# A change to a kernel

A Trainium2 kernel in raw Bass. Each change is traced through the code before it is run; then its result is given, and at the end why.

## The inputs

From the reference program:

~~~python
D_MODEL = 1024
BATCH = 1
SEQ = 256
DEPTH = 2
N_META = 16
BLOCK = 128
SSD_HEADS = 8
SSD_HEAD_DIM = 64
SSD_D = SSD_HEADS * SSD_HEAD_DIM
SSD_GROUPS = 2
SSD_STATE = 64
SSD_CONV = 4
SSD_CONV_DIM = SSD_D + 2 * SSD_GROUPS * SSD_STATE
FOX_HEADS = 4
FOX_HEAD_DIM = 64
FOX_D = FOX_HEADS * FOX_HEAD_DIM
MLA_HEADS = 4
MLA_Q_LORA = 256
MLA_KV_LORA = 128
MLA_NOPE = 64
MLA_ROPE = 32
MLA_V = 64
MLA_D = MLA_HEADS * MLA_V
ROPE_THETA = 10000.0
D_MIX = SSD_D + FOX_D + MLA_D
IN_SIZES = [SSD_D, SSD_CONV_DIM, SSD_HEADS,
            FOX_D, FOX_D, FOX_D, FOX_HEADS,
            MLA_Q_LORA, MLA_KV_LORA, MLA_ROPE]
N_IN = sum(IN_SIZES)
IN_SPLITS = [int(s) for s in np.cumsum(IN_SIZES)[:-1]]
D_FF = 2816
ALPHA = (2 * DEPTH) ** 0.25
BETA = (8 * DEPTH) ** -0.25
EPS = 1e-5
POOL_WIDTH = D_MODEL // 4
FOURIER_WIDTH = D_MODEL // 4
ATTN_WIDTH = D_MODEL // 2
POOL_WINDOWS = (2, 4, 8, 16)
N_POOL_GROUPS = len(POOL_WINDOWS)
POOL_GROUP_DIM = POOL_WIDTH // N_POOL_GROUPS
def setup_inputs(seed=0):
    out = dict(first_inputs(seed))
    for name, value in second_inputs(seed + 1).items():
        if name != "x":
            out[name + "_2"] = value
    return out
def setup_inputs(seed=0):
    import zlib
    import numpy as np
    out = dict(_drawn_inputs(seed))
    spreads = {}
    factors = {'conv_b': 3.887,
     'd_skip': 8.0,
     'ssd_norm_g': 5.646,
     'mla_q_norm_g': 8.0,
     'mla_kv_norm_g': 8.0,
     'lam_k1_2': 5.152,
     'lam_k2_2': 8.0}
    for name, (base, spread) in spreads.items():
        noise = np.random.default_rng([zlib.crc32(name.encode()), seed]).standard_normal(out[name].shape)
        drawn = base * np.exp(spread * noise) if base else spread * noise
        out[name] = __import__('jax').numpy.asarray(drawn.astype(out[name].dtype))
    for name, factor in factors.items():
        out[name] = (out[name] * factor).astype(out[name].dtype)
    return out
~~~

## The kernel

This version passes the check below. Parts that the changes do not touch are left out, as marked.

~~~python
from contextlib import ExitStack
import numpy as np
import concourse.bass as bass
from concourse import mybir
F32 = mybir.dt.float32
F32R = mybir.dt.float32r
ALU = mybir.AluOpType
ACT = mybir.ActivationFunctionType
AX_X = mybir.AxisListType.X
P = 128
D = 1024
KD = D // P
DEPTH = 2
SEQ = 256
N_META = 16
T1 = SEQ + N_META
T2 = SEQ
# ... lines 18 to 26 left out
IN1, IN2, OUTB = 20, 16, 8
UP_PAIRS, DOWN_PAIRS = NF, KD
FFN_PAIRS = UP_PAIRS + DOWN_PAIRS
# ... lines 30 to 37 stand in the diff
SSD_HEADS, FOX_HEADS, MLA_HEADS, HD, ROPE = 8, 4, 4, 64, 32
CONV = 4
LOG_EXP_SET = 6
# ... lines 41 to 73 left out
ATT_HEADS = 4
# ... lines 75 to 149 left out
        self.sem, self.per_layer, self.start = sem, per_layer, start
    def at(self, layer, n):
        return layer * self.per_layer + (n + self.start)
def build(nc, hidden0, w_up, w_down, w_in1, w_out1, w_in2, w_out2, prm1, prm2, consts, out):
    with ExitStack() as ctx:
        def sb(name, shape, dt=F32):
            return ctx.enter_context(nc.sbuf_tensor(name, shape, dt))
        def sem(name):
            return ctx.enter_context(nc.semaphore(name))
# ... lines 159 to 170 left out
        pj = sb("pj", [P, IN1, T1])
# ... lines 172 to 180 left out
        h_sum = sb("h_sum", [P, T1])
        sq_sum = sb("sq_sum", [P, T1])
# ... lines 183 to 191 left out
        ps = ctx.enter_context(nc.psum_tensor("ps", [P, 8, 512], F32))
# ... lines 193 to 203 left out
        def con(name, w=128, rows=slice(0, P)):
            return cst[rows, CC[name]:CC[name] + w]
# ... lines 206 to 252 left out
        mean_ready = sem("mean_ready")
# ... lines 254 to 261 left out
        plain_ready = sem("plain_ready")
        square_mean = sem("square_mean")
# ... lines 264 to 267 left out
        h_summed = sem("h_summed")
        sq_summed = sem("sq_summed")
        ln_sq = sem("ln_sq")
        rms_sq = sem("rms_sq")
        var_ready = sem("var_ready")
# ... lines 273 to 330 left out
        folded = signal("folded", 1)
# ... lines 332 to 349 left out
        t2_ready = signal("t2_ready", ATT_HEADS)
        at2_ready = signal("at2_ready", ATT_HEADS)
# ... lines 352 to 416 left out
        FFN_T, UP_T, DOWN_T = FFN_PAIRS // 2, UP_PAIRS // 2, DOWN_PAIRS // 2
        SEC1 = {"ffn1": 0, "in": FFN_T, "out": FFN_T + IN1 // 4, "ffn2": FFN_T + IN1 // 4 + OUTB // 4}
        SEC2 = {"ffn1": 0, "in": FFN_T, "out": FFN_T + IN2 // 4, "ffn2": FFN_T + IN2 // 4 + OUTB // 4}
# ... lines 420 to 425 left out
        IN_BANKS, PAIR_BANK, T_BANK = 3, 3, 5
# ... lines 427 to 432 left out
        block = ctx.enter_context(nc.Block())
        @block.sync
        def _(sp):
# ... lines 436 to 460 left out
            def load_part(k0, k1, landed):
                dst = raw[:, 0, 0:2 * W_NARROW].rearrange("p (u w) -> p u w", u=2)[:, :, k0 * P:k1 * P]
                src = w_up[0].rearrange("p (u w) -> p u w", u=2)[:, :, k0 * P:k1 * P]
                sp.dma_start(dst, src).then_inc(landed, 16)
# ... lines 465 to 477 left out
            for c, (k0, k1) in enumerate(OUT_PARTS):
                sp.wait_ge(out_ready, c + 1)
                sp.dma_start(out[:, k0:k1, :], pj[:, k0:k1, 0:T2]).then_inc(stored, 16)
            sp.wait_ge(stored, 16 * len(OUT_PARTS))
        @block.tensor
        def _(pe):
            mm = nc.tensor.matmul
            tr = nc.tensor.transpose
            def three(dst, j, cols, xa, xb, first, last):
# ... lines 487 to 496 stand in the diff
            def first_pair(turn, event, bank, T, xs=None, before={}, order=range(KD), ready=x_ready):
                xa, xb = xs or x_of(T)
                pe.wait_ge(lo_done, turn * 4 + 2)
                for n, k in enumerate(order):
                    if n in before:
                        before[n]()
                    pe.wait_ge(ready, event * KD + (n + 1))
                    for u in range(2):
                        c = u * W_NARROW + k * P
                        last = three(ps[:, bank + u, 0:T], 0, slice(c, c + P), xa[:, k, 0:T], xb[:, k, 0:T],
                                     n == 0, n == KD - 1)
                        if n == KD - 1:
                            last.then_inc(unit_used, 1)
            def opening_pair():
# ... lines 511 to 524 left out
                for k in range(HEAD, KD):
                    pe.wait_ge(x_ready, k + 1)
                    for u in range(2):
                        step(w_lo, x_hi, u, k)
                        step(w_hi, x_lo, u, k)
# ... lines 530 to 545 stand in the diff
                        pe.wait_ge(up_free, q * NF + f + (CREDIT - 1))
                        for u in range(2):
                            narrow_unit(turn0 + half * 2 + (1 + i // 2), j, u, ps[:, 2 * j + u, 0:T], T)
            def level_up(q, turn0, norm, T):
                N, xs = T + 2, (plain_hi, plain_lo)
                def unit(turn, j, u):
# ... lines 552 to 558 stand in the diff
                with pe.Fori(0, (UP_T - 1) // 2) as half:
                    for i in range(4):
                        f, j = half * 4 + (2 + i), i % 2
                        pe.wait_ge(up_free, q * NF + f + (CREDIT - 1))
                        for u in range(2):
                            unit(turn0 + half * 2 + (1 + i // 2), j, u)
            def crossing_up(q, turn0, event, norm, T):
# ... lines 566 to 572 stand in the diff
                pe.wait_ge(up_free, q * NF + (CREDIT + 1))
                first_pair(turn0 + 1, event, 0, T, None, {k + 2: lambda k=k: first_square(k) for k in range(KD - 2)})
                last_squares()
                pe.wait_ge(up_free, q * NF + (CREDIT + 2))
                for u in range(2):
                    narrow_unit(turn0 + 1, 1, u, ps[:, 2 + u, 0:T], T)
                with pe.Fori(2, UP_T) as it:
                    for j in range(2):
                        pe.wait_ge(up_free, q * NF + it * 2 + (j - 1 + CREDIT))
                        for u in range(2):
# ... lines 583 to 603 stand in the diff
                if k == KD - 1:
                    last.then_inc(var_ready, 1)
# ... lines 606 to 632 left out
            def mixer1(l, turn0, event):
                def block(i):
                    if i >= IN_BANKS:
                        pe.wait_ge(proj_scaled.sem, proj_scaled.at(l, i - IN_BANKS + 1))
                    narrow_unit(turn0 + i // 4, (i // 2) % 2, i % 2, ps[:, i % IN_BANKS, 0:N1], N1)
# ... lines 638 to 640 left out
                def latent_sums():
# ... lines 642 to 644 left out
                    mm(ps[:, 6, 0:T1], con("ones128"), lat_sq[:, 0, :], start=True, stop=True).then_inc(mla_ss.sem, 1)
# ... lines 646 to 679 left out
                def rotate_queries():
                    pe.wait_ge(kv_ready.sem, kv_ready.at(l, 1))
                    mm(ps[:, 5, 0:T1], con("rot"), qraw, start=True, stop=True).then_inc(qrot_done.sem, 1)
# ... lines 683 to 732 left out
                def att_s(pair):
# ... lines 734 to 743 left out
                    def dst(i, e):
# ... lines 745 to 766 left out
                def att_t(pair):
# ... lines 768 to 786 left out
                def att_o(pair):
# ... lines 788 to 808 left out
                    if Q_FIRST[l] == 0:
                        for o, p, hd in heads:
# ... lines 811 to 817 stand in the diff
                block(5)
                token_rows()
                block(6)
                up_queries()
                block(7)
                block(8)
                up_keys_values()
                block(9)
                block(10)
# ... lines 827 to 850 left out
                block(19)
                ssd_sums()
                att_t(3)
                fox_values(1)
                return {3: lambda: att_o(3)}
            def mixer2(l, turn0, event, norm):
                def block(i):
                    if i >= IN_BANKS:
                        pe.wait_ge(proj2_ready.sem, proj2_ready.at(l, i - IN_BANKS + 1))
# ... lines 860 to 865 stand in the diff
                            mm(ps[:, 5, at:at + P], fold[:, e, c, :], con(name), start=True, stop=True)
                    mm(ps[:, 6, 510:512], con("ccos"), pj[:, F0:F0 + 2, 0], start=True, stop=True).then_inc(pq_done.sem, 1)
                def token_sums():
                    pe.wait_ge(pq_ready.sem, pq_ready.at(l, 1))
                    for e, (name, bank) in enumerate((("cs", 6), ("ss", 7))):
                        for b in range(2):
                            last = mm(ps[:, bank, HALF * b:HALF * (b + 1)], pq[:, 2 * e + b, :], con(name, HALF),
                                      start=True, stop=True)
                    last.then_inc(uv_done.sem, 1)
                def fourier_out():
                    pe.wait_ge(f2_ready.sem, f2_ready.at(l, 1))
                    for b in range(2):
                        for k in range(2):
                            c = P2["fourw"] + 256 * k + P * b
                            last = mm(ps[:, 6, 256 * b:256 * b + T2], prm[:, c:c + P], y4[:, k, :],
                                      start=k == 0, stop=k == 1)
                    last.then_inc(f3_done.sem, 1)
                def pool_out():
                    pe.wait_ge(pm_ready.sem, pm_ready.at(l, 1))
                    for g in range(4):
                        c = P2["poolw"] + 64 * (g // 2)
                        last = mm(ps[head_rows(g), POOL_BANK, 256 * (g // 2):256 * (g // 2) + T2], prm[head_rows(g), c:c + 64],
                                  poolm[head_rows(g), g // 2, :], start=True, stop=True)
                    last.then_inc(py_done.sem, 1)
# ... lines 890 to 895 left out
                def value_tokens(pair, i):
                    n = V0 + 2 * pair
                    turn, j, bank = turn0 + n // 4, (n // 2) % 2, (n + i) % IN_BANKS
                    if pair == 0:
                        pe.wait_ge(proj2_ready.sem, proj2_ready.at(l, V0 - 2 + i))
                    elif i == 0:
                        pe.wait_ge(proj2_ready.sem, proj2_ready.at(l, V0))
# ... lines 903 to 906 left out
                    dst, t = ps[:, bank, 0:256], slice(P * i, P * i + P)
# ... lines 908 to 916 left out
                def att_s(hh):
                    pe.wait_ge(proj2_ready.sem, proj2_ready.at(l, K[hh] + 1))
                    if hh > 0:
                        pe.wait_ge(nm2_ready.sem, nm2_ready.at(l, 4 * hh))
                    for i in range(2):
                        for j in range(2):
                            last = mm(ps[:, S2_BANK + j, 256 * i:256 * i + T2], pj[head_rows(j), Q[hh], P * i:P * i + P],
                                      pj[head_rows(j), K[hh], 0:T2], start=True, stop=True)
                    last.then_inc(s2_ready.sem, 1)
                def att_t(hh):
                    pe.wait_ge(a2_ready.sem, a2_ready.at(l, hh + 1))
                    if hh > 0:
                        pe.wait_ge(at2_ready.sem, at2_ready.at(l, hh))
                    for i in range(2):
                        for k in range(2):
                            c = 256 * k + P * i
                            last = tr(ps[:, T2_BANK, c:c + P], attn[:, hh % 2, i, P * k:P * k + P], ident)
                    last.then_inc(t2_ready.sem, 1)
                def att_o(hh):
                    pe.wait_ge(at2_ready.sem, at2_ready.at(l, hh + 1))
                    pe.wait_ge(v_ready.sem, v_ready.at(l, 2 * (hh // 2) + 2))
                    if hh == 0:
                        pe.wait_ge(x_ready, (event + 1) * KD + 2)
                    if hh == 2:
                        pe.wait_ge(nm2_ready.sem, nm2_ready.at(l, 4 * ATT_HEADS))
                    dst = ps[:, O2_BANK[hh], 256 * (hh % 2):256 * (hh % 2) + T2]
# ... lines 943 to 945 left out
                def mean_squares(pair):
                    pe.wait_ge(v_ready.sem, v_ready.at(l, 4))
                    for hh in (2 * pair, 2 * pair + 1):
                        pe.wait_ge(o2_sq.sem, o2_sq.at(l, hh + 1))
                        last = mm(ps[:, SS2_BANK[pair], 256 * (hh % 2):256 * (hh % 2) + T2], con("ones128"), sqo[:, hh, :],
                                  start=True, stop=True)
                    last.then_inc(o2_ss.sem, 1)
                first_pair(turn0, event, 0, T2)
                rms_mean_square(norm)
                block(2)
                block(3)
                rstd_columns()
# ... lines 958 to 986 stand in the diff
            pe.nop().then_inc(unit_used, START)
            pe.wait_ge(ones_set, 1)
            for n in range(CLOCK_STEPS):
                mm(ps[:, 7, 0:T2], rstd[:, 0:P], rstd[:, 0:T2], start=True, stop=True)
            for l in range(DEPTH):
# ... lines 992 to 998 stand in the diff
                down(q, t0 + SEC1["ffn1"] + UP_T, r0, T1)
                pe.wait_ge(prm_in, l * 16 + 16)
                last_heads = mixer1(l, t0 + SEC1["in"], l * 2 + 1)
                out_proj(t0 + SEC1["out"], l * 2 + 2, r0 + 1, T, (x_hi, x_lo), OUT1_BANK, last_heads)
                level_up(q + 1, t0 + SEC1["ffn2"], r0 + 1, T)
                down(q + 1, t0 + SEC1["ffn2"] + UP_T, r0 + 2, T)
            for l in range(DEPTH):
                t0, q, e0, r0 = l * TURNS2 + BLOCK2_TURN, l * 2 + 2 * DEPTH, l * 4 + EVENT2, l * 3 + 3 * DEPTH
# ... lines 1007 to 1021 stand in the diff
            def hi_unit(j, u, width):
                c = slice(u * width, (u + 1) * width)
# ... lines 1024 to 1049 left out
            def up(q, turn0, T, crossing=False):
# ... lines 1051 to 1073 left out
            def square(norm, resid, m, T):
                act.wait_ge(resid_ready, resid * KD + (m + 1 + CREDIT))
                if isinstance(m, int):
                    dst, src = pj[:, KD + m, 0:T], h[:, m, T1 - T:T1]
                else:
                    dst, src = pj[:, bass.ds(m + KD, 1), 0:T], h[:, bass.ds(m, 1), T1 - T:T1]
                fn(dst, src, ACT.Square).then_inc(rms_sq, 1)
            def closing_gain(k):
                fn(pj[:, k, 0:T2], h[:, k, T1 - T2:T1], ACT.Identity, scale=par(P2, "nextg", k)).then_inc(gained, 1)
# ... lines 1083 to 1130 left out
            def root(number, T, eps):
                act.wait_ge(var_ready, number + 1)
# ... lines 1133 to 1176 left out
            def level_norm(norm, next_turn, T):
                act.wait_ge(mean_ready, norm + 1)
# ... lines 1179 to 1181 left out
                act.wait_ge(var_ready, norm + 1)
# ... lines 1183 to 1227 left out
            def crossing_norm(norm, next_turn, T):
                act.wait_ge(mean_ready, norm + 1)
# ... lines 1230 to 1232 left out
                act.wait_ge(var_ready, norm + 1)
# ... lines 1234 to 1236 left out
            def crossing_up(q, turn0, T):
                for k in range(KD):
# ... lines 1239 to 1246 left out
                    fn(y_squares[:, k, :], c, ACT.Square).then_inc(rms_sq, 1)
# ... lines 1248 to 1259 left out
            def mixer1(l, turn0):
                def weights(unit):
                    hi_next(turn0 * 4 + unit)
                def bias(i):
                    act.wait_ge(proj_scaled.sem, proj_scaled.at(l, i + 1))
                    fn(pj[:, i, :], pj[:, i, :], ACT.Identity, bias=wblk[:, i:i + 1]).then_inc(proj_ready.sem, 1)
                def rows():
# ... lines 1267 to 1272 left out
                    fn(row_l[ROWS, :], row_l[ROWS, :], ACT.Ln, bias=con("one", 1, ROWS)).then_inc(rows_ln.sem, 1)
                def latent_squares():
                    act.drain()
                    fn(lat_sq, pj[:, CKV:CKV + 3, :], ACT.Square).then_inc(mla_sq.sem, 1)
# ... lines 1277 to 1294 left out
                def gates():
                    for i in range(Z0, Z0 + 4):
                        act.wait_ge(proj_scaled.sem, proj_scaled.at(l, i + 1))
                        fn(pj[:, i, :], pj[:, i, :], ACT.Silu, bias=wblk[:, i:i + 1]).then_inc(proj_ready.sem, 1)
# ... lines 1299 to 1310 left out
                def exps(n_):
                    act.wait_ge(nm_ready.sem, nm_ready.at(l, n_ + 1))
                    s = n_ % 4
                    for i, (t, n) in list(enumerate(QTILES))[Q_FIRST[l]:]:
                        p = prob[0:n, s, S_COL[i]:S_COL[i] + KEYS[i]]
                        last = fn(p, p, ACT.Exp, bias=nmax1[0:n, s, i:i + 1], scale=-1.0, accum_out=asum1[0:n, s, i:i + 1])
                    last.then_inc(exp_done.sem, 1)
# ... lines 1318 to 1346 left out
                def ssd_high(c):
                    act.wait_ge(ssd_cat.sem, ssd_cat.at(l, c + 1))
                    fn(x_hi[:, SSD_SLOT + c, 0:OUT_T[l]], pj[:, c, T1 - OUT_T[l]:T1], ACT.Copy).then_inc(cat_hi.sem, 1)
# ... lines 1350 to 1428 left out
            def mixer2(l, turn0):
                def weights(unit):
                    turn, j, u = turn0 + unit // 4, (unit // 2) % 2, unit % 2
                    act.wait_ge(raw_landed[j], turn * 16 + 16)
                    act.wait_ge(unit_used, turn0 * 4 + (unit - 3 + START))
                    hi_unit(j, u, W_NARROW)
# ... lines 1435 to 1449 left out
                def fourier_high():
                    act.wait_ge(f3_done.sem, f3_done.at(l, 1))
                    fn(cat_hi2[:, 2:4, :], halves(6), ACT.Copy).then_inc(cat2_hi.sem, 2)
                def pool_high():
                    act.wait_ge(py_done.sem, py_done.at(l, 1))
                    for b in range(2):
                        fn(cat_hi2[:, b, :], ps[:, POOL_BANK, 256 * b:256 * b + T2], ACT.Identity, scale=par(P2, "pscale", b))\
                            .then_inc(cat2_hi.sem, 1)
                def exps(hh):
                    s = hh % 2
                    for c in range(4):
                        act.wait_ge(nm2_ready.sem, nm2_ready.at(l, 4 * hh + c + 1))
                        p = prob2[:, s, c, :]
                        last = fn(p, p, ACT.Exp, bias=nmax[:, s, c:c + 1], scale=-1.0, accum_out=asum[:, s, c:c + 1])
                    last.then_inc(exp2_done.sem, 1)
# ... lines 1465 to 1467 left out
                def value_tokens(pair, i):
                    if i == 0:
                        act.wait_ge(v_done.sem, v_done.at(l, pair + 1))
                    else:
                        act.wait_ge(unit_used, turn0 * 4 + (V0 + 2 * pair + 2 + START))
                    act.wait_ge(rstd_column.sem, rstd_column.at(l, 1))
                    fn(vtok[:, i, 256 * pair:256 * pair + 256], ps[:, (V0 + 2 * pair + i) % IN_BANKS, 0:256], ACT.Identity,
                       scale=rstd_tok[:, i:i + 1]).then_inc(v_ready.sem, 1)
                def at_copy(hh):
                    act.wait_ge(t2_ready.sem, t2_ready.at(l, hh + 1))
                    fn(attn_t[:, hh, :, :], halves(T2_BANK), ACT.Copy).then_inc(at2_ready.sem, 1)
# ... lines 1479 to 1489 left out
                def att_high(hh):
                    act.wait_ge(att_cat.sem, att_cat.at(l, hh + 1))
                    fn(cat_hi2[:, 4 + hh, :], pj[:, Q[hh], 0:T2], ACT.Copy).then_inc(cat2_hi.sem, 1)
# ... lines 1493 to 1496 left out
                rstd_columns()
                weights(7)
# ... lines 1499 to 1540 stand in the diff
                    fn(first_part(w_hi, u, k0, k1), first_part(raw, u, k0, k1), ACT.Copy).then_inc(done, 1)
                for i in pieces:
                    act.wait_ge(h_in[i], 16)
                    for k in range(*H_PIECES[i]):
                        fn(x_hi[:, k, 0:T1], h[:, k, :], ACT.Copy).then_inc(xh_first, 1)
            opening(head_landed, 0, HEAD, head_hi, (0, 1))
            opening(raw_landed[0], HEAD, KD, hi_done, (2,))
# ... lines 1548 to 1592 left out
        def _(dve):
# ... lines 1594 to 1606 left out
            def up(q, turn0, T, *last_waits, crossing=False):
# ... lines 1608 to 1681 left out
            def resid(alpha, m, bank, T):
                c = slice(m, m + 1) if isinstance(m, int) else bass.ds(m, 1)
                dst = h[:, c, T1 - T:T1]
                v.scalar_tensor_tensor(out=dst, in0=dst, scalar=alpha, in1=ps[:, bank:bank + 1, 0:T],
                                       op0=ALU.mult, op1=ALU.add).then_inc(resid_ready, 1)
# ... lines 1687 to 1692 left out
            def plain_low(level, gain, k, T):
                dve.wait_ge(plain_high_done, level * KD + (k + 1))
                v.scalar_tensor_tensor(out=plain_lo[:, k, 0:T], in0=h[:, k, T1 - T:T1], scalar=plain_par(gain, k),
                                       in1=plain_hi[:, k, 0:T].bitcast(F32), op0=ALU.mult, op1=ALU.subtract)\
                    .then_inc(plain_ready, 1)
            def level_down(turn0, T, gains, offsets, after=None):
                crossing = after and after[1] == "crossg"
                for m in range(KD):
# ... lines 1701 to 1717 left out
                    v.scalar_tensor_tensor(out=c, in0=ps[:, 4 + m % 2, 0:T], scalar=0.5, in1=c,
                                           op0=ALU.mult, op1=ALU.add).then_inc(resid_ready, 1)
# ... lines 1720 to 1739 left out
            def level_norm(norm, next_turn, T):
                lo_unit(next_turn, 1, 1, W_NARROW)
                dve.wait_ge(neg_ready, norm + 1)
                dve.wait_ge(square_mean, norm + 1)
                v.tensor_tensor(std[:, 1, 0:T], ps[:, 7, 0:T], std[:, 1, 0:T], ALU.subtract)
                dve.drain()
                v.tensor_scalar(std[:, 1, 0:T], std[:, 1, 0:T], 0.0, None, ALU.max).then_inc(var_ready, 1)
                root(norm)
            def level_up(q, turn0, level, T):
                ha, hb = hid_of(T)
                def pair(it, j, width):
# ... lines 1751 to 1761 left out
                    v.scalar_tensor_tensor(out=half, in0=neg_mean[:, 0:T], scalar=upb[:, T + 1:T + 2],
                                           in1=upb[:, 0:T], op0=ALU.mult, op1=ALU.add).then_inc(up_free, 1)
# ... lines 1764 to 1767 left out
                    v.scalar_tensor_tensor(out=half, in0=half, scalar=wcol[:, 2 * j + 1:2 * j + 2], in1=silu[:, j, 0:T],
                                           op0=ALU.add, op1=ALU.mult).then_inc(prod_ready, 1)
# ... lines 1770 to 1918 left out
            def mixer1(l, turn0):
# ... lines 1920 to 1939 left out
                def rotate(dst, plain, bank, ready):
# ... lines 1941 to 1943 left out
                    v.tensor_tensor(dst, rot_t[:, 0, :], rot_t[:, 1, :], ALU.add).then_inc(ready.sem, 1)
# ... lines 1945 to 1981 left out
                def scale(i):
                    dve.wait_ge(unit_used, turn0 * 4 + (i + 1 + START))
                    block = ps[:, i % IN_BANKS, :]
# ... lines 1985 to 1988 left out
                    v.tensor_tensor(pj[:, i, :], pj[:, i, :], rstd[:], ALU.mult).then_inc(proj_scaled.sem, 1)
                def weights(unit):
                    lo_next(turn0 * 4 + unit)
# ... lines 1992 to 2009 left out
                def skip(c):
                    dve.wait_ge(y_ready.sem, y_ready.at(l, c + 1))
                    v.scalar_tensor_tensor(out=xc[:, c, :], in0=xc[:, c, :], scalar=par(P1, "dskip", c),
                                           in1=ps[:, Y_BANK[c], 0:T1], op0=ALU.mult, op1=ALU.add).then_inc(y_taken.sem, 1)
                def gate(c):
                    dve.drain()
                    dve.wait_ge(proj_ready.sem, proj_ready.at(l, Z0 + 4))
                    v.tensor_tensor(xc[:, c, :], xc[:, c, :], pj[:, Z0 + c, :], ALU.mult).then_inc(yz_ready.sem, 1)
# ... lines 2018 to 2024 left out
                def maxima(n_):
                    dve.wait_ge(s_ready.sem, s_ready.at(l, n_ // 2 + 1))
                    if n_ >= 4:
                        dve.wait_ge(t_ready.sem, t_ready.at(l, n_ // 2 - 1))
                    s = n_ % 4
                    for i, (t, n) in list(enumerate(QTILES))[Q_FIRST[l]:]:
                        c = slice(S_COL[i], S_COL[i] + KEYS[i])
                        last = v.tensor_tensor_reduce(out=prob[0:n, s, c], in0=ps[0:n, PAIR_BANK + n_ % 2, c],
                                                      in1=con("after", S_W)[0:n, c],
                                                      scale=-(FOX_SCALE if n_ // 2 % 2 else MLA_SCALE), scalar=3.0e38,
                                                      op0=ALU.add, op1=ALU.min, accum_out=nmax1[0:n, s, i:i + 1])
                    last.then_inc(nm_ready.sem, 1)
# ... lines 2037 to 2161 left out
            def mixer2(l, turn0):
# ... lines 2163 to 2171 left out
                def mirrored_sums():
                    dve.wait_ge(cosine_ready.sem, cosine_ready.at(l, 1))
                    sine = ps[:, 7, 0:2 * HALF].rearrange("p (a s) -> p a s", a=2)
                    v.tensor_tensor(y4[:, :, 0:HALF], cosine, sine, ALU.add)
                    v.tensor_tensor(y4[:, :, T2 - 1:HALF - 1:-1], cosine[:, :, 1:HALF - 1], sine[:, :, 1:HALF - 1], ALU.subtract)\
                        .then_inc(f2_ready.sem, 1)
                def fourier_low():
                    dve.wait_ge(cat2_hi.sem, cat2_hi.at(l, 2))
                    v.tensor_tensor(cat_lo2[:, 2:4, :], ps[:, 6, :].rearrange("p (a t) -> p a t", a=2),
                                    cat_hi2[:, 2:4, :].bitcast(F32), ALU.subtract).then_inc(x_ready, 2)
                def pool_low():
                    dve.wait_ge(cat2_hi.sem, cat2_hi.at(l, 4))
                    for b in range(2):
                        v.scalar_tensor_tensor(out=cat_lo2[:, b, :], in0=ps[:, POOL_BANK, 256 * b:256 * b + T2],
                                               scalar=par(P2, "pscale", b), in1=cat_hi2[:, b, :].bitcast(F32),
                                               op0=ALU.mult, op1=ALU.subtract).then_inc(x_ready, 1)
                def maxima(hh):
                    dve.drain()
                    dve.wait_ge(s2_ready.sem, s2_ready.at(l, hh + 1))
                    s = hh % 2
                    for j in range(2):
                        for i in range(2):
                            c = 2 * j + i
                            v.tensor_tensor_reduce(out=prob2[:, s, c, :], in0=ps[:, S2_BANK + j, 256 * i:256 * i + T2],
                                                   in1=alibi[:, hh, i, :], scale=-ATT_SCALE, scalar=3.0e38,
                                                   op0=ALU.add, op1=ALU.min, accum_out=nmax[:, s, c:c + 1])\
                                .then_inc(nm2_ready.sem, 1)
                def difference(hh):
                    dve.wait_ge(exp2_done.sem, exp2_done.at(l, hh + 1))
                    if hh >= 2:
                        dve.wait_ge(t2_ready.sem, t2_ready.at(l, hh - 1))
                    s = hh % 2
                    v.reciprocal(rsum[:, s, :], asum[:, s, :])
                    dve.drain()
                    v.tensor_scalar(rlam[:, s, :], rsum[:, s, 2:4], neg_lam, None, ALU.mult)
                    for i in range(2):
                        v.tensor_scalar(prob2[:, s, i, :], prob2[:, s, i, :], rsum[:, s, i:i + 1], None, ALU.mult)
                    dve.drain()
                    for i in range(2):
                        last = v.scalar_tensor_tensor(out=attn[:, s, i, :], in0=prob2[:, s, 2 + i, :],
                                                      scalar=rlam[:, s, i:i + 1], in1=prob2[:, s, i, :],
                                                      op0=ALU.mult, op1=ALU.add)
                    last.then_inc(a2_ready.sem, 1)
# ... lines 2215 to 2229 left out
                def weights(unit):
                    lo_unit(turn0 + unit // 4, (unit // 2) % 2, unit % 2, W_NARROW)
# ... lines 2232 to 2240 left out
                maxima(0)
                scale(4)
# ... lines 2243 to 2273 stand in the diff
                att_low(1)
                weights(18)
# ... lines 2276 to 2285 left out
            def opening(k0, k1, hi, lo, pieces):
# ... lines 2287 to 2326 left out
            for l in range(DEPTH):
# ... lines 2328 to 2339 left out
                if l < DEPTH - 1:
                    down(t0 + SEC2["ffn2"] + UP_T, 1.0, T2, x0 + 2, "nextg")
                    lo_unit(t0 + TURNS2, 1, 1, W_NARROW)
                else:
                    last_down(t0 + SEC2["ffn2"] + UP_T)
                root(n0 + 2)
                dve.drain().then_inc(prm_free, 1)
            for k0, k1 in OUT_PARTS:
                dve.wait_ge(gained, k1)
                part = pj[:, k0:k1, 0:T2]
                v.tensor_tensor(part, part, rstd[:, 0:T2].rearrange("p (a t) -> p a t", a=1).broadcast_to([P, k1 - k0, T2]),
# ... lines 2351 to 2378 stand in the diff
                nc.gpsimd.tensor_tensor(fold[:, 0, :, :], early_half, late_half, ALU.add)
                nc.gpsimd.tensor_tensor(fold[:, 1, :, :], early_half, late_half, ALU.subtract).then_inc(folded.sem, 1)
            def window_means(l):
                two, four = windows
                a = pj[:, A0:A0 + 2, :]
# ... lines 2384 to 2386 left out
                pool.wait_ge(proj2_ready.sem, proj2_ready.at(l, A0 + 2))
                nc.gpsimd.tensor_tensor(two[:, :, 1:T1], a[:, :, 0:T1 - 1], a[:, :, 1:T1], ALU.add)
# ... lines 2389 to 2424 left out
            for l in range(DEPTH):
# ... lines 2426 to 2428 left out
                nc.gpsimd.dma_start(prm[:, 0:P1_W], prm1[l]).then_inc(prm_in, 16)
                level_sums(l * 3, T1)
# ... lines 2431 to 2437 stand in the diff
                nc.gpsimd.dma_start(cst[:, dst:dst + w], consts[:, src:src + w]).then_inc(consts_in, 16)
            for l in range(DEPTH):
# ... lines 2440 to 2449 stand in the diff
def in_pairs(b):
    n, p, w = b.shape
# ... lines 2452 to 2500 left out
        last = l == DEPTH - 1
# ... lines 2502 to 2544 left out
~~~

## The check

Each version is built for the chip and then run in the instruction-level simulator with its race detector on. The run must end, and the outputs must be finite and agree with the reference within bounds. A version can fail by a data race, a semaphore race, a deadlock, NaN or inf, wrong values, a read of memory that it has not written, or a refusal by the build. The simulator fills memory that was never written with NaN and refuses most reads of bytes that still belong to an earlier tile.

## Change 1, to the kernel above

~~~diff
--- before.py
+++ after.py
@@ -30,8 +30,8 @@
 LAYER1_PAIRS = 2 * FFN_PAIRS + IN1 // 2 + OUTB // 2
 LAYER2_PAIRS = 2 * FFN_PAIRS + IN2 // 2 + OUTB // 2
 PAD_PAIRS = 2
-F0, A0, V0 = 4, 10, 12
-Q, K, V = (0, 2, 6, 8), (1, 3, 7, 9), (12, 13, 14, 15)
+F0, A0, V0 = 6, 2, 12
+Q, K, V = (0, 4, 8, 10), (1, 5, 9, 11), (12, 13, 14, 15)
 CAT_ORDER = (2, 3, 0, 1, 4, 5, 6, 7)
 MISC, CKV, CQ0, XBC0, Z0 = 0, 1, 2, 4, 15
 FQ, FK, FV = (10, 13), (11, 14), (12, 19)
@@ -487,10 +487,12 @@
                 mm(dst, w_lo[:, j, cols], xa, start=first, stop=False)
                 mm(dst, w_hi[:, j, cols], xb, start=False, stop=False)
                 return mm(dst, w_hi[:, j, cols], xa, start=False, stop=last)
-            def narrow_unit(turn, j, u, dst, T, xs=None):
+            def narrow_unit(turn, j, u, dst, T, xs=None, before={}):
                 xa, xb = xs or x_of(T)
                 pe.wait_ge(lo_done, turn * 4 + (2 * j + u + 1))
                 for k in range(KD):
+                    if k in before:
+                        before[k]()
                     c = u * W_NARROW + k * P
                     last = three(dst, j, slice(c, c + P), xa[:, k, 0:T], xb[:, k, 0:T], k == 0, k == KD - 1)
                 last.then_inc(unit_used, 1)
@@ -530,16 +532,15 @@
                         last = step(w_hi, x_hi, u, k, stop=k == KD - 1)
                         if k == KD - 1:
                             last.then_inc(unit_used, 1)
-            def up(q, turn0, event, T, after_first, before={}, opening=False):
+            def up(q, turn0, event, T, before={}, opening=False):
                 pe.wait_ge(up_free, q * NF + (CREDIT - 1))
                 if opening:
                     opening_pair()
                 else:
-                    first_pair(turn0, event, 0, T, None, before)
-                after_first()
+                    first_pair(turn0, event, 0, T)
                 pe.wait_ge(up_free, q * NF + CREDIT)
                 for u in range(2):
-                    narrow_unit(turn0, 1, u, ps[:, 2 + u, 0:T], T)
+                    narrow_unit(turn0, 1, u, ps[:, 2 + u, 0:T], T, before=before if u == 0 else {})
                 with pe.Fori(0, (UP_T - 1) // 2) as half:
                     for i in range(4):
                         f, j = half * 4 + (2 + i), i % 2
@@ -552,7 +553,7 @@
                     narrow_unit(turn, j, u, ps[:, 2 * j + u, 0:N], N, xs)
                 pe.wait_ge(up_free, q * NF + (CREDIT - 1))
                 first_pair(turn0, LEVEL_NORM[norm], 0, N, xs,
-                           {2: lambda: mean(norm, T), 5: lambda: level_variance(norm, T)}, ready=plain_ready)
+                           {5: lambda: mean(norm, T), 7: lambda: level_variance(norm, T)}, ready=plain_ready)
                 pe.wait_ge(up_free, q * NF + CREDIT)
                 for u in range(2):
                     unit(turn0, 1, u)
@@ -566,7 +567,7 @@
                 N, xs = T + 2, (plain_hi, plain_lo)
                 pe.wait_ge(up_free, q * NF + (CREDIT - 1))
                 first_pair(turn0, LEVEL_NORM[norm], 0, N, xs,
-                           {1: lambda: mean(norm, T), 3: lambda: level_variance(norm, T)}, ready=plain_ready)
+                           {1: lambda: mean_of_parts(norm, T), 3: lambda: variance_of_parts(norm, T)}, ready=plain_ready)
                 pe.wait_ge(up_free, q * NF + CREDIT)
                 for u in range(2):
                     narrow_unit(turn0, 1, u, ps[:, 2 + u, 0:N], N, xs)
@@ -583,21 +584,28 @@
                             narrow_unit(turn0 + it, j, u, ps[:, 2 * j + u, 0:T], T)
             def level_variance(norm, T):
                 pe.wait_ge(sq_summed, norm + 1)
+                mm(ps[:, 7, 0:T], con("onesD"), sq_sum[:, 0:T], start=True, stop=True).then_inc(square_mean, 1)
+            def mean(norm, T):
+                pe.wait_ge(h_summed, norm + 1)
+                mm(ps[:, 6, 0:T], con("onesD"), h_sum[:, 0:T], start=True, stop=True).then_inc(mean_ready, 1)
+            def variance_of_parts(norm, T):
+                pe.wait_ge(sq_summed, norm + 1)
                 mm(ps[:, 7, 0:T], con("onesD"), sq_sum[:, 0:T], start=True, stop=False)
                 pe.wait_ge(ln_sq, norm * KD + KD)
                 mm(ps[:, 7, 0:T], con("onesD"), squares[KD - 1][:, 0:T], start=False, stop=True).then_inc(square_mean, 1)
-            def mean(norm, T):
+            def mean_of_parts(norm, T):
                 pe.wait_ge(h_summed, norm + 1)
                 mm(ps[:, 6, 0:T], con("onesD"), h_sum[:, 0:T], start=True, stop=False)
                 pe.wait_ge(resid_ready, norm * KD + (KD + CREDIT))
                 mm(ps[:, 6, 0:T], con("onesD"), h[:, KD - 1, T1 - T:T1], start=False, stop=True).then_inc(mean_ready, 1)
-            def mean_square(sums, last_square, n_squares, T):
-                pe.wait_ge(sq_summed, sums)
-                mm(ps[:, 7, 0:T], con("onesD"), sq_sum[:, 0:T], start=True, stop=False)
-                pe.wait_ge(last_square, n_squares)
-                mm(ps[:, 7, 0:T], con("onesD"), pj[:, 2 * KD - 1, 0:T], start=False, stop=True).then_inc(var_ready, 1)
             def rms_mean_square(norm):
-                mean_square(norm + 3 * DEPTH, rms_sq, norm * KD + KD, T2)
+                pe.wait_ge(sq_summed, norm + 3 * DEPTH)
+                mm(ps[:, 7, 0:T2], con("onesD"), sq_sum[:, 0:T2], start=True, stop=True).then_inc(var_ready, 1)
+            def last_mean_square():
+                pe.wait_ge(sq_summed, 6 * DEPTH)
+                mm(ps[:, 7, 0:T2], con("onesD"), sq_sum[:, 0:T2], start=True, stop=False)
+                pe.wait_ge(rms_sq, (3 * DEPTH + 1) * KD)
+                mm(ps[:, 7, 0:T2], con("onesD"), pj[:, 2 * KD - 1, 0:T2], start=False, stop=True).then_inc(var_ready, 1)
             def first_square(k):
                 pe.wait_ge(rms_sq, k + 1)
                 last = mm(ps[:, 7, 0:T2], con("onesD"), y_squares[:, k, :], start=k == 0, stop=k == KD - 1)
@@ -811,7 +819,7 @@
                             last = mm(o[:, 0:N_META], v[0:N_META, 0, hd], p[0:N_META, PT_META:PT_END1], start=True, stop=True)
                     last.then_inc(o_ready.sem, 1)
                 first_pair(turn0, event, 0, N1, None,
-                           {2: lambda: mean(l * 3, T1), 4: lambda: level_variance(l * 3, T1)})
+                           {3: lambda: mean(l * 3, T1), 5: lambda: level_variance(l * 3, T1)})
                 blocks(2, 4)
                 rotary_key()
                 latent_sums()
@@ -860,6 +868,7 @@
                     narrow_unit(turn0 + i // 4, (i // 2) % 2, i % 2, ps[:, i % IN_BANKS, 0:T2], T2)
                 def feature_sums():
                     pe.wait_ge(folded.sem, folded.at(l, 1))
+                    pe.wait_ge(at2_ready.sem, at2_ready.at(l, 1))
                     for e, name in enumerate(("ccos", "csin")):
                         for c in range(2):
                             at = P * (2 * e + c)
@@ -958,29 +967,29 @@
                 att_s(0)
                 block(4)
                 block(5)
+                block(6)
                 att_s(1)
-                block(6)
+                att_t(0)
+                block(7)
+                block(8)
                 feature_sums()
-                block(7)
+                block(9)
                 token_sums()
-                att_t(0)
-                block(8)
-                att_s(2)
-                block(9)
                 att_t(1)
                 block(10)
-                fourier_out()
-                att_s(3)
+                att_s(2)
                 block(11)
                 value_tokens(0, 0)
+                fourier_out()
+                pool_out()
+                att_s(3)
+                value_tokens(0, 1)
                 att_t(2)
-                value_tokens(0, 1)
-                att_t(3)
                 value_tokens(1, 0)
                 att_o(0)
                 att_o(1)
+                att_t(3)
                 value_tokens(1, 1)
-                pool_out()
                 mean_squares(0)
                 pe.wait_ge(nm2_ready.sem, nm2_ready.at(l, 4 * ATT_HEADS))
                 return {1: lambda: att_o(2), 2: lambda: att_o(3), 4: lambda: mean_squares(1)}
@@ -992,7 +1001,7 @@
                 t0, q, r0 = l * TURNS1, l * 2, l * 3
                 T = OUT_T[l]
                 if l == 0:
-                    up(q, t0 + SEC1["ffn1"], 0, T1, lambda: None, opening=True)
+                    up(q, t0 + SEC1["ffn1"], 0, T1, opening=True)
                 else:
                     level_up(q, t0 + SEC1["ffn1"], r0 - 1, T1)
                 pe.wait_ge(consts_in, 16)
@@ -1007,15 +1016,15 @@
                 if l == 0:
                     crossing_up(q, t0 + SEC2["ffn1"], e0, 3 * DEPTH - 1, T2)
                 else:
-                    up(q, t0 + SEC2["ffn1"], e0, T2, lambda: rms_mean_square(l * 3))
+                    up(q, t0 + SEC2["ffn1"], e0, T2, {1: lambda: rms_mean_square(l * 3)})
                 down(q, t0 + SEC2["ffn1"] + UP_T, r0, T2)
                 pe.wait_ge(prm_in, l * 16 + (16 * DEPTH + 16))
                 pe.wait_ge(consts_in, 16 * (1 + len(CONST_PARTS)))
                 pieces = mixer2(l, t0 + SEC2["in"], e0 + 1, l * 3 + 1)
                 out_proj(t0 + SEC2["out"], e0 + 2, r0 + 1, T2, (cat_hi2, cat_lo2), OUT2_BANK, pieces, CAT_ORDER)
-                up(q + 1, t0 + SEC2["ffn2"], e0 + 3, T2, lambda: rms_mean_square(l * 3 + 2))
+                up(q + 1, t0 + SEC2["ffn2"], e0 + 3, T2, {1: lambda: rms_mean_square(l * 3 + 2)})
                 down(q + 1, t0 + SEC2["ffn2"] + UP_T, r0 + 2, T2)
-            rms_mean_square(3 * DEPTH)
+            last_mean_square()
         @block.scalar
         def _(act):
             fn = nc.scalar.activation
@@ -1499,42 +1508,42 @@
                 exps(0)
                 weights(8)
                 weights(9)
+                weights(10)
+                at_copy(0)
                 exps(1)
+                weights(11)
+                weights(12)
                 f_tokens()
-                weights(10)
+                weights(13)
                 cosine_sums()
-                weights(11)
-                at_copy(0)
-                weights(12)
+                at_copy(1)
+                weights(14)
                 exps(2)
-                weights(13)
-                at_copy(1)
-                fourier_high()
-                weights(14)
-                exps(3)
                 weights(15)
                 value_tokens(0, 0)
-                at_copy(2)
+                fourier_high()
+                pool_high()
+                exps(3)
                 value_tokens(0, 1)
                 weights(16)
+                at_copy(2)
                 weights(17)
-                at_copy(3)
                 value_tokens(1, 0)
                 square_o(0)
                 square_o(1)
+                at_copy(3)
                 value_tokens(1, 1)
-                pool_high()
                 rstd_o((0, 1))
-                weights(18)
                 att_high(0)
                 att_high(1)
                 square_o(2)
+                weights(18)
                 square_o(3)
-                weights(19)
                 rstd_o((2,))
                 rstd_o((3,))
                 att_high(2)
                 att_high(3)
+                weights(19)
             def opening(landed, k0, k1, done, pieces):
                 act.wait_ge(landed, 16)
                 for u in range(2):
@@ -2243,31 +2252,31 @@
                 weights(7)
                 scale(5)
                 weights(8)
-                maxima(1)
+                difference(0)
                 scale(6)
                 weights(9)
-                difference(0)
+                maxima(1)
                 scale(7)
                 weights(10)
-                mirrored_sums()
                 scale(8)
                 weights(11)
-                maxima(2)
+                difference(1)
                 scale(9)
                 weights(12)
-                difference(1)
+                mirrored_sums()
                 scale(10)
                 weights(13)
-                maxima(3)
+                maxima(2)
                 scale(11)
-                fourier_low()
                 weights(14)
                 difference(2)
                 weights(15)
+                fourier_low()
+                pool_low()
+                maxima(3)
+                weights(16)
                 difference(3)
-                weights(16)
                 weights(17)
-                pool_low()
                 norm_o(0)
                 norm_o(1)
                 att_low(0)
@@ -2351,28 +2360,27 @@
                                 ALU.mult).then_inc(out_ready, 1)
         @block.gpsimd
         def _(pool):
-            def sum_chunks(dst, chunk, ready, before, done, T):
-                for k in range(1, KD - 1):
-                    pool.wait_ge(ready, before + (k + 1))
-                    last = nc.gpsimd.tensor_tensor(dst[:, 0:T], chunk(0) if k == 1 else dst[:, 0:T], chunk(k), ALU.add)
-                    if k < KD - 2:
-                        pool.drain()
-                last.then_inc(done, 1)
-            def level_sums(norm, T):
-                for k in range(1, KD - 1):
+            def level_sums(norm, T, n_chunks=KD):
+                for k in range(1, n_chunks):
                     pool.wait_ge(resid_ready, norm * KD + (k + 1 + CREDIT))
                     one = nc.gpsimd.tensor_tensor(h_sum[:, 0:T], h[:, 0, T1 - T:T1] if k == 1 else h_sum[:, 0:T],
                                                   h[:, k, T1 - T:T1], ALU.add)
-                    if k == KD - 2:
+                    if k == n_chunks - 1:
                         one.then_inc(h_summed, 1)
                     pool.wait_ge(ln_sq, norm * KD + (k + 1))
                     two = nc.gpsimd.tensor_tensor(sq_sum[:, 0:T], squares[0][:, 0:T] if k == 1 else sq_sum[:, 0:T],
                                                   squares[k][:, 0:T], ALU.add)
-                    if k < KD - 2:
+                    if k < n_chunks - 1:
                         pool.drain()
                 two.then_inc(sq_summed, 1)
-            def rms_norm_sums(norm):
-                sum_chunks(sq_sum, lambda k: pj[:, KD + k, 0:T2], rms_sq, norm * KD, sq_summed, T2)
+            def rms_norm_sums(norm, n_chunks=KD):
+                for k in range(1, n_chunks):
+                    pool.wait_ge(rms_sq, norm * KD + (k + 1))
+                    last = nc.gpsimd.tensor_tensor(sq_sum[:, 0:T2], pj[:, KD, 0:T2] if k == 1 else sq_sum[:, 0:T2],
+                                                   pj[:, KD + k, 0:T2], ALU.add)
+                    if k < n_chunks - 1:
+                        pool.drain()
+                last.then_inc(sq_summed, 1)
             def fold_tokens(l):
                 pool.wait_ge(proj2_ready.sem, proj2_ready.at(l, F0 + 2))
                 early_half, late_half = pj[:, F0:F0 + 2, 1:P + 1], pj[:, F0:F0 + 2, T2 - 1:P - 1:-1]
@@ -2431,7 +2439,7 @@
                 spread_rows(l)
                 residual(l)
                 level_sums(l * 3 + 1, T)
-                level_sums(l * 3 + 2, T)
+                level_sums(l * 3 + 2, T, KD if l < DEPTH - 1 else KD - 1)
             pool.wait_ge(rms_sq, KD)
             for n, (dst, src, w) in enumerate(CONST_PARTS):
                 pool.wait_ge(hid_ready, 2 * DEPTH * NF + CONST_PAIR + CONST_STEP * n)
@@ -2440,10 +2448,10 @@
                 pool.wait_ge(prm_free, l + 1)
                 nc.gpsimd.dma_start(prm[:, 0:P2_W], prm2[l]).then_inc(prm_in, 16)
                 rms_norm_sums(l * 3 + 1)
+                window_means(l)
                 fold_tokens(l)
-                window_means(l)
                 rms_norm_sums(l * 3 + 2)
-                rms_norm_sums(l * 3 + 3)
+                rms_norm_sums(l * 3 + 3, KD if l < DEPTH - 1 else KD - 1)
 def blocks_of(w, n_chunks):
     k, n = w.shape
     return w.reshape(n_chunks, P, n // P, P).transpose(2, 1, 0, 3).reshape(n // P, P, n_chunks * P)
~~~

### Trace

1. The diff, in order.
- Constants: `F0, A0, V0` become 6, 2, 12; Q = (0,4,8,10), K = (1,5,9,11). These index `pj` and `proj2_ready`.
- `narrow_unit` gains `before`. `up` drops `after_first` and hooks into unit (1,0).
- `level_up` hooks move to 5 and 7, mixer1's to 3 and 5. The crossing uses `mean_of_parts` and `variance_of_parts`.
- `mean`, `level_variance` and `rms_mean_square` become single matmuls (banks 6, 7). `last_mean_square` is new.
- `feature_sums` waits on `at2_ready`.
- mixer2 is reordered on PE, ACT and DVE.
- Pool sums take `n_chunks`; `window_means` runs before `fold_tokens`.

2. Is the block map still a permutation? Q and K hold 0,1,4,5,8,9,10,11; A holds 2,3; F holds 6,7; V holds 12 to 15. All 16 are named once. The host packing and `scale` bodies are left out.

3. Do sum lengths match their readers? `level_sums(l*3+2, T, KD if l < DEPTH - 1 else KD - 1)`: norm 2 sums chunks 0..7 and is read by `level_up(..., r0 - 1, T1)` with r0 = 3, single matmul. Norm 5 sums 0..6, and `crossing_up(..., 3*DEPTH - 1, ...)` adds chunk 7. Norms 0, 1, 3 and 4 are full on both sides. RMS norms 1 to 5 are full; norm 6 stops at chunk 6 and `last_mean_square` adds `pj[:, 15]`. No chunk is lost or counted twice.

4. Do the counts match? Level norms 0..5 give `sq_summed` 6. RMS norm 1 gives 7 = 1 + 3*DEPTH, norm 6 gives 12 = 6*DEPTH. `(3*DEPTH + 1)*KD` = 56 is norm 6's last square. `h_summed` comes from the last `one`, `sq_summed` from the last `two`; each earlier trip drains. Correct.

5. The dropped PE waits on `resid_ready` and `ln_sq`: Pool now waits `resid_ready` at k = 7 (norm*KD + 8 + CREDIT) and `ln_sq` norm*KD + 8, and PE waits for Pool. Data order holds, and the next sums overwrite after later PE work that follows these matmuls.

6. Can the RMS hook inside `narrow_unit` stall? Unit (1,0) first waits `lo_done` turn*4 + 3. The printed DVE tail puts `lo_unit(t0 + TURNS2, 1, 1, W_NARROW)`, one unit later, before `root(n0 + 2)`, so DVE has converted unit (1,0) before needing the variance. `up_free` q*NF + CREDIT asks only for the former phase's evacuations. ACT's order here is left out. The open group is in bank 2 and the extra matmul in bank 7, so `first_mm` clears nothing of it.

7. Level hooks at 5 and 7: `plain_ready` does not wait for the mean in the printed `plain_low`, and Pool needs nothing from these PE steps. No cycle shown.

8. mixer2, first trips. PE runs blocks 4, 5, 6, then `att_s(1)`: `proj2_ready` 6 from `scale(5)`, `nm2_ready` 4 from `maxima(0)`. DVE runs `difference(0)` after `weights(8)`; ACT has `exps(0)` before `weights(8)`. `att_t(0)` meets `a2_ready` 1. ACT `weights(10)` needs 7 used units, blocks 0..6, all issued before `att_t(0)`. `at_copy(0)` then runs. `maxima(1)` follows `scale(6)` and `att_s(1)` follows block 6. This part advances.

9. Middle. ACT `weights(11)` and `weights(12)` need 8 and 9 units; PE has issued blocks 7 and 8. `feature_sums` needs `folded`, from `proj2_ready` 8 by `scale(7)`, and `at2_ready` 1. `f_tokens` leads to `token_sums`. ACT `weights(13)` needs 10 units; block 9 precedes `token_sums`. `att_t(1)` needs `difference(1)`, placed after `scale(8)` and after ACT's `exps(1)`. `mirrored_sums` needs `cosine_sums`, which waits only for `token_sums`. `att_s(2)` has `proj2_ready` 10 and `nm2_ready` 8.

10. Late trips. Block 11 needs `proj2_ready` 9. ACT `weights(14)` and `weights(15)` need 11 and 12 units. `fourier_low` needs `fourier_high`; `pool_low` needs `cat2_hi` 4, which ACT gives before `exps(3)`. PE's `att_s(3)` follows `pool_out` and needs `nm2_ready` 12 and `proj2_ready` 12, from `maxima(2)` and `scale(11)`, both earlier on DVE. `att_t(2)` meets `difference(2)`. ACT `weights(16)` needs 13 units, after both value passes. `difference(3)` needs `exps(3)`. `att_o(1)` comes before `att_t(3)`, as `square_o(1)` does before `at_copy(3)`. No cycle.

11. PSUM bank 5 has an added wait: `feature_sums` writes it and `att_t` writes T2_BANK, whose number is left out. If they coincide, `at2_ready` 1 covers the first read-out, and `token_sums`' `pq_ready` covers `f_tokens` before `att_t(1)`. Bank 6: `fourier_out` waits `f2_ready`, after the cosine copy. Bank 7: the sine is read before `f2_ready`, which PE meets ahead of `pool_out`. POOL_BANK's number is left out; were it 7, this closes it.

12. SBUF slots. `maxima(2)` rewrites slot 0 of `prob2` after `difference(0)`; `maxima(3)` slot 1 after `difference(1)`, which had waited for `exps(1)`. `difference(2)` and `(3)` wait `t2_ready` 1 and 2 before `attn`. Squares land in `pj` 8..15 and the scales follow the variance, hence Pool's reads.

13. Pool: `window_means` waits `proj2_ready` A0 + 2 = 4, satisfied by `scale(3)`; `fold_tokens` then waits 8. Three lines before the first wait, and the place of `windows`, are left out.

14. ACT now ends with `weights(19)` after `att_high(3)`. Does DVE ask for unit 19 before `norm_o(3)`? Its tail is left out; printed is only `weights(18)` after `att_low(1)`, and ACT's `weights(18)` needs `square_o(2)`, from `att_o(2)` in the output projection. That starts on units 16 and 17, converted earlier. PE's `x_ready` for order positions 0..3 comes from `fourier_low` and `pool_low`, so `att_o(2)` is reached.

15. Cat order: `fourier_low` then `pool_low` still give chunks 2,3 then 0,1, as CAT_ORDER reads them. The count 2 that `att_o(0)` waits for is still the Fourier increment.

16. No printed line yields a fault. The riskiest new access is bank 5 shared by `att_t(0)` and `feature_sums`, closed by the added `at2_ready` wait; the remaining doubt is in DVE's hidden tail. A pass is forecast.

Verdict before the run: it passes the check (chance of passing: 77 in 100).

### Result

The version passed the check. It also gave the right result on a Trainium2 chip.

## Why change 1 passed

A near version failed with a data race:

~~~text
PsumBankConflict: PSUM bank conflict (core 0): PE WRITE(ps) and the earlier Activation READ(ps) both use PSUM bank 5, partitions 0-31, and nothing orders them: the earlier instruction is Activation instruction #962 and engine PE is only synchronized with Activation instructions through #960.
Prior Instruction I-11177 : ACT Activation wait:S[t2_ready]>=1 out=[dt.float32@cst_set+5195:[[7427, 128], [1, 512]]] in=[dt.float32@ps_set+2560:[[4096, 128], [1, 512]], 0, 1, 0] func=ActivationFunctionType.Copy  update:S[at2_ready]++1
[cut]
~~~

From that version to this one:

~~~diff
--- before.py
+++ after.py
@@ -869,4 +869,5 @@
                 def feature_sums():
                     pe.wait_ge(folded.sem, folded.at(l, 1))
+                    pe.wait_ge(at2_ready.sem, at2_ready.at(l, 1))
                     for e, name in enumerate(("ccos", "csin")):
                         for c in range(2):
~~~

The easiest place to break was PSUM bank 5 in `mixer2`. The change moves `att_t(0)` ahead of `feature_sums()` on the Tensor engine. `att_t(0)` transposes into `ps[:, T2_BANK, ...]`, and ACT's `at_copy(0)` reads that bank through `halves(T2_BANK)`. `feature_sums` then writes `ps[:, 5, at:at + P]`.

The near version's message shows that both are bank 5: the unordered earlier access is an Activation Copy that waits `t2_ready` >= 1, reads from `ps_set+2560` (5 times 512) and increments `at2_ready`. That is `at_copy(0)`. The message says PE was synchronized with Activation only through #960, while the copy is #962. It does not print the PE write; it is likely the first matmul of `feature_sums`, since the versions differ only by a wait placed ahead of it.

`folded` comes from Pool after `proj2_ready`, so it says nothing about ACT's copy. The added `pe.wait_ge(at2_ready.sem, at2_ready.at(l, 1))` waits for the increment attached to the copy itself, so the bank has been read out first.

The rule is in the message and in the Trainium skill's PSUM page: two engines on one bank and 32-partition quadrant must be ordered. The page says the chip does not arbitrate this, so the wait matters there too.

The trace in hindsight. The forecast was right. Step 11 decided it: bank 5, with `at2_ready` 1 covering the first read-out; step 16 named it the riskiest access. The message settles the doubt about `T2_BANK`: it is 5.

Step 10's counts for `att_s(3)` hold: K[3] is 11, so `proj2_ready` 12 is right, and `nm2_ready` is 4 times 3, which is 12. 

Steps 2, 6, 11, 13 and 14 leaned on left-out lines: host packing, ACT's order in the up phase, POOL_BANK, `windows`, and DVE's tail. The pass shows that none of them broke the simulated run.

To carry over. When a matmul group is moved behind another engine's pending read-out of the same PSUM bank, check that a wait that covers the reader's completion stands before the first write; a semaphore from a third engine that has not waited for that completion, itself or through another engine, here `folded`, does not cover it.
